# A change to a kernel

A Trainium2 kernel in Tile. Each change is traced through the code before it is run; then its result is given, and at the end why.

## The inputs

From the reference program:

~~~python
D_MODEL = 1024
BATCH = 1
SEQ = 256
DEPTH = 2
N_MIXERS = 2
N_CONV_LAYERS = (DEPTH + 1) // 2
N_ATTN_LAYERS = DEPTH // 2
N_HEADS = 16
HEAD_DIM = D_MODEL // N_HEADS
MOBA_BLOCK = 256
MOBA_TOP_K = 3
Q_CHUNK = 64
CONV_WIDTH = 31
D_FF = 4 * D_MODEL
N_MOD = 6
EPS = 1e-6
kernel_name = "hybrid_conv_moba_adaln_trunk"
_drawn_inputs = setup_inputs
def setup_inputs(seed: int = 0) -> dict:
    key = jax.random.key(seed)
    ks = iter(jax.random.split(key, 32))
    nrm = lambda shape, s: jax.random.normal(next(ks), shape, jnp.float32) * s
    D = D_MODEL
    return {
        "x": nrm((BATCH, SEQ, D), 1.0),
        "c": nrm((BATCH, D), 1.0),
        "ada_w": nrm((DEPTH, D, N_MOD * D), 0.5 * D ** -0.5),
        "ada_b": nrm((DEPTH, N_MOD * D), 0.02),
        "mix_norm_g": 1.0 + nrm((DEPTH, D), 0.1),
        "mlp_norm_g": 1.0 + nrm((DEPTH, D), 0.1),
        "conv_w_in": nrm((N_CONV_LAYERS, D, 2 * D), D ** -0.5),
        "conv_b_in": nrm((N_CONV_LAYERS, 2 * D), 0.02),
        "conv_dw": nrm((N_CONV_LAYERS, CONV_WIDTH, D), CONV_WIDTH ** -0.5),
        "conv_dw_b": nrm((N_CONV_LAYERS, D), 0.02),
        "conv_ln_g": 1.0 + nrm((N_CONV_LAYERS, D), 0.1),
        "conv_ln_b": nrm((N_CONV_LAYERS, D), 0.02),
        "conv_w_out": nrm((N_CONV_LAYERS, D, D), D ** -0.5),
        "conv_b_out": nrm((N_CONV_LAYERS, D), 0.02),
        "attn_w_qkv": nrm((N_ATTN_LAYERS, D, 3 * D), D ** -0.5),
        "attn_q_norm_g": 1.0 + nrm((N_ATTN_LAYERS, HEAD_DIM), 0.1),
        "attn_k_norm_g": 1.0 + nrm((N_ATTN_LAYERS, HEAD_DIM), 0.1),
        "attn_w_o": nrm((N_ATTN_LAYERS, D, D), D ** -0.5),
        "mlp_w1": nrm((DEPTH, D, D_FF), D ** -0.5),
        "mlp_w2": nrm((DEPTH, D_FF, D), D_FF ** -0.5),
    }
def setup_inputs(seed=0):
    import zlib
    import numpy as np
    out = dict(_drawn_inputs(seed))
    spreads = {}
    factors = {'conv_b_in': 8.0,
     'conv_dw_b': 7.632,
     'conv_ln_b': 8.0,
     'conv_b_out': 8.0,
     'attn_q_norm_g': 8.0,
     'attn_k_norm_g': 6.435}
    for name, (base, spread) in spreads.items():
        noise = np.random.default_rng([zlib.crc32(name.encode()), seed]).standard_normal(out[name].shape)
        drawn = base * np.exp(spread * noise) if base else spread * noise
        out[name] = __import__('jax').numpy.asarray(drawn.astype(out[name].dtype))
    for name, factor in factors.items():
        out[name] = (out[name] * factor).astype(out[name].dtype)
    return out
~~~

## The kernel

This version passes the check below. Parts that the changes do not touch are left out, as marked.

~~~python
from contextlib import ExitStack
import concourse.bass as bass
import concourse.tile as tile
from concourse import mybir
from concourse.masks import make_identity
from concourse._compat import with_exitstack
F32 = mybir.dt.float32
F32R = mybir.dt.float32r
I32 = mybir.dt.int32
AF = mybir.ActivationFunctionType
OP = mybir.AluOpType
AX = mybir.AxisListType
P = 128
S = 256
D = 1024
KT = D // P
FF = 4096
H = 16
DH = 64
TAPS = 31
EPS = 1e-6
NE = S + 2
PE_CONV = (2, 3, 4, 5, 6, 7)
DVE_CONV = (0, 1)
@with_exitstack
def trunk(ctx, tc, x, c, ada_w, ada_b, mix_g, mlp_g, w_in, b_in, dw, dw_b, ln_g, ln_b, w_out, b_out,
          w_qkv, qn_g, kn_g, w_o, w1, w2, out):
    nc = tc.nc
    sy, act, dve, pool, pe = nc.sync, nc.scalar, nc.vector, nc.gpsimd, nc.tensor
    ctx.enter_context(tc.manual_schedule(engines={mybir.EngineType.PE}))
    const = ctx.enter_context(tc.tile_pool(name="const", bufs=1))
    wp = ctx.enter_context(tc.tile_pool(name="wp", bufs=3))
    work = ctx.enter_context(tc.tile_pool(name="work", bufs=3))
    small = ctx.enter_context(tc.tile_pool(name="small", bufs=4))
    mmp = ctx.enter_context(tc.tile_pool(name="mmp", bufs=4, space=bass.MemoryType.PSUM))
    axp = ctx.enter_context(tc.tile_pool(name="axp", bufs=3, space=bass.MemoryType.PSUM))
    dram = ctx.enter_context(tc.tile_pool(name="dram", bufs=6, space=bass.MemoryType.DRAM))
    def aux(name):
        return axp.tile([P, 512], F32, name=name, tag="ax")
    def held(name):
        return axp.tile([P, 512], F32, name=name, tag="a1", bufs=1)
    def mm_bank(name):
        return mmp.tile([P, 512], F32, name=name, tag="mm")
# ... lines 44 to 46 left out
    def at(d, f):
        later.append((clock[0] + d, f))
# ... lines 49 to 61 left out
    cp = cctx.enter_context(tc.tile_pool(name="conv", bufs=1))
    sp = cctx.enter_context(tc.tile_pool(name="start", bufs=1))
    kctx = ExitStack()
    kp_ = kctx.enter_context(tc.tile_pool(name="keep", bufs=4))
    ident = const.tile([P, P], F32, name="ident")
    make_identity(nc, ident)
# ... lines 68 to 70 left out
    def stage(name, parts, eng):
        rows = sp.tile([P, P], F32, name=name + "r")
# ... lines 73 to 82 left out
    def stage_t(name, rows):
        n = rows.shape[0]
        ps = aux("vt")
        pe.transpose(ps[:, :n], rows, ident[:n, :n])
        cols[name] = const.tile([P, n], F32, name=name)
        dve.tensor_copy(cols[name], ps[:, :n])
    def V(name, i=0, n=1):
# ... lines 90 to 96 stand in the diff
    dve.memset(warm, 0.0)
    act.activation(warm, warm, AF.Sigmoid)
    rows_b = stage("vb", [("mix", v128(mix_g), 16), ("adab", v128(ada_b), 96)], act)
# ... lines 100 to 111 stand in the diff
    pool.memset(onesD, 1.0 / D)
    hsel = const.tile([P, 32], F32, name="hsel")
    pool.memset(hsel, 0.0)
    for h in range(2):
        pool.memset(hsel[h * DH:(h + 1) * DH, h:h + 1], 1.0 / DH)
    xT = const.tile([P, KT, S], F32, name="xT")
    xh = const.tile([P, KT, NE], F32R, name="xh")
    xl = const.tile([P, KT, NE], F32R, name="xl")
    pool.memset(xh[:, :, S:].bitcast(F32), 0.0)
    pool.memset(xl[:, :, S:].bitcast(F32), 0.0)
    rs_ext = const.tile([P, NE], F32, name="rs_ext")
    pool.memset(rs_ext, 1.0)
    mod = const.tile([P, 2, 6, KT], F32, name="mod")
    gm = const.tile([P, 2, 2, KT], F32, name="gm")
    ones32 = const.tile([P, 32], F32, name="ones32")
# ... lines 127 to 132 stand in the diff
        i = small.tile([P, 16], I32, name="rsq_i", tag="rsq_i")[:, :n]
        dve.tensor_scalar(i, v.bitcast(I32), 1, None, op0=OP.logical_shift_right)
        dve.tensor_scalar(y.bitcast(I32), i, -1.0, float(0x5F3759DF), op0=OP.mult, op1=OP.add)
        for _ in range(3):
            dve.tensor_mul(t, y, y)
            dve.scalar_tensor_tensor(t, t, -0.5, v, op0=OP.mult, op1=OP.mult)
            dve.scalar_tensor_tensor(y, t, 1.5, y, op0=OP.add, op1=OP.mult)
        return y
    def raw():
        return wp.tile([P, 2048], F32, name="raw", bufs=5)
    def load(src):
        r = raw()
        sy.dma_start(r, src)
        return r
    def split(r, pool_kt=3, parts=1):
        wh = wp.tile([P, 2048], F32R, name="wh")
        wl = wp.tile([P, 2048], F32R, name="wl")
        n = 2048 // parts
        for a in range(0, 2048, n):
            act.copy(wh[:, a:a + n], r[:, a:a + n])
            m = a + n - 256 * pool_kt
            dve.tensor_sub(wl[:, a:m], r[:, a:m], wh[:, a:m].bitcast(F32))
            if pool_kt:
                pool.tensor_tensor(wl[:, m:a + n], r[:, m:a + n], wh[:, m:a + n].bitcast(F32), op=OP.subtract)
        return wh, wl
    def kmajor(src):
        return src.rearrange("(k p) n -> p k n", p=P)
    def mm3(ps, wh, wl, ah, al, start, stop, **kw):
        pe.matmul(ps, wh, ah, start=start, stop=False, **kw)
        pe.matmul(ps, wh, al, start=False, stop=False, **kw)
        pe.matmul(ps, wl, ah, start=False, stop=stop, **kw)
        tick()
# ... lines 165 to 175 left out
    def ada_q(l, v, q, r):
        r = r.rearrange("p (k n) -> p k n", k=KT)
        ps = aux("ada")
        for k in range(KT):
            g = k % 4
            pe.matmul(ps[32 * g:32 * g + 32, 0:256], cond[:, k, :], r[:, k, :], start=(k < 4), stop=(k >= 4),
                      tile_position=(0, 32 * g), skip_group_check=True)
        rs = work.tile([P, 256], F32, name="ada_s", bufs=2)
        act.copy(rs, ps[:, :256])
        def fin():
            pc = aux("adac")
# ... lines 187 to 190 left out
    def gemv4(ps, vec32, r, first, last):
        for g in range(4):
            pe.matmul(ps[32 * g:32 * g + 32, 0:256], vec32, r[:, 256 * g:256 * g + 256], start=first, stop=last,
                      tile_position=(0, 32 * g), skip_group_check=True)
    def gemv4_copy(ps):
        rs = work.tile([P, 256], F32, name="ada_s", bufs=2)
        act.copy(rs, ps[:, :256])
        return rs
    def gemv4_cols(rs):
        pc = aux("adac")
        for i in range(2):
            pe.matmul(pc[:, 4 * i:4 * i + 4], rs[:, i * P:(i + 1) * P], sel4, start=True, stop=True)
        return pc[:, :8].rearrange("p (i g) -> p g i", i=2)
    def colsum(vec, put, d=16):
        ps = aux("cs")
        for g in range(4):
            pe.matmul(ps[32 * g:32 * g + 32, 0:256], ones32, vec[:, 256 * g:256 * g + 256], start=True, stop=True,
                      tile_position=(0, 32 * g), skip_group_check=True)
        rs = gemv4_copy(ps)
        at(d, lambda: put(gemv4_cols(rs)))
    ada_ps = {}
    def ada_load(l, v, kp):
        return load(kmajor(ada_w[l, 2 * kp * P:(2 * kp + 2) * P, v * D:(v + 1) * D]))
    def ada_pe(l, v, kp, r, bank=held):
        if kp == 0:
            ada_ps[l, v] = bank("ada")
        for j in range(2):
            gemv4(ada_ps[l, v], cond[:, 2 * kp + j, :], r[:, 1024 * j:1024 * j + 1024],
                  kp == 0 and j == 0, kp == 3 and j == 1)
# ... lines 220 to 226 stand in the diff
        for c0 in (0, 512):
            a = ada_ps[l, v][:, c0:c0 + 512]
            for j in range(2):
                k = 2 * kp + j
                w = r[:, 1024 * j + c0:1024 * j + c0 + 512]
                if k == 0:
                    dve.tensor_scalar(a, w, cond[:, k, 0:1], None, op0=OP.mult)
                else:
                    dve.scalar_tensor_tensor(a, w, cond[:, k, 0:1], a, op0=OP.mult, op1=OP.add)
# ... lines 236 to 264 stand in the diff
        for j in range(4):
            sy.dma_start(Dr[32 * j:32 * j + (8 if j < 3 else 7), :], dw[0, j::4, :])
        dwr = sp.tile([TAPS, len(DVE_CONV), P], F32, name="dwr")
        pool.dma_start(dwr, dw[0].rearrange("t (i p) -> t i p", p=P)[:, :len(DVE_CONV), :])
        return Dr, dwr
    def conv_consts(Dr, dwr):
        T = work.tile([P, D], F32, name="Tq", tag="ada_a", bufs=2)
        dve.transpose(T, Dr)
        dve.tensor_copy(dq.rearrange("p a (g q) -> p (a g) q", g=4), T.rearrange("p (n q) -> p n q", q=32)[:, :, :8])
        ps = aux("dwp")
        for i in DVE_CONV:
            pe.transpose(ps[:, TAPS * i:TAPS * (i + 1)], dwr[:, i, :], ident[:TAPS, :TAPS])
        n = len(DVE_CONV)
        dve.tensor_copy(dwT.rearrange("p a b -> p (a b)"), ps[:, :n * TAPS])
    UT = {}
    def glu(i, psa, psg, ba, bg):
        sg = cp.tile([P, S], F32, name="sg", bufs=3)
        act.activation(sg, psg, AF.Sigmoid, bias=bg)
        UT[i] = cp.tile([P, 288], F32, **({"name": "u", "bufs": 3} if i in PE_CONV else {"name": f"u{i}"}))
# ... lines 284 to 315 stand in the diff
        if t == 0:
            dve.tensor_scalar(v, u[:, 0:S], dwT[:, i, 0:1], V("dw_b", i), op0=OP.mult, op1=OP.add)
        else:
            dve.scalar_tensor_tensor(v, u[:, t:t + S], dwT[:, i, t:t + 1], v, op0=OP.mult, op1=OP.add)
    def load_q(v, q):
        return load(kmajor(ada_w[0, :, v * D + q * 256:v * D + (q + 1) * 256]))
    def load_in(kp, hf):
        r = kp_.tile([P, 2048], F32, name="keep") if hf == 0 else raw()
        for j in range(2):
            sy.dma_start(r[:, 1024 * j:1024 * j + 1024].rearrange("p (a n) -> p a n", a=2),
# ... lines 326 to 337 stand in the diff
    def in_mm(kp, wh, wl, outs):
        ns = (0, 4, 1, 5, 2, 6, 3, 7)
        order = [(n, j) for n in ns for j in range(2)] if kp == 3 else [(n, j) for j in range(2) for n in ns]
        for m, (n, j) in enumerate(order):
            i = 2 * kp + j
            o = 1024 * j + n * P
            mm3(outs[n], wh[:, o:o + P], wl[:, o:o + P], xh[:, i, :S], xl[:, i, :S],
                start=(i == 0 and n % 2 == 0), stop=(i == KT - 1), skip_group_check=True)
            if m % 2 == 1:
                aside(1)
    banks = [mm_bank("ci") for _ in range(4)]
# ... lines 349 to 364 stand in the diff
            fin()
            for i in (2 * q, 2 * q + 1):
                put_h1(i)
        at(3, go)
    shw = cp.tile([P, D], F32, name="shw")
    def shift_h(q):
        fin = ada_q(0, 0, q, rq[0, q])
        def go():
            fin()
            for i in (2 * q, 2 * q + 1):
                put_h2(i)
            for c0 in (0, 512):
                a = shw[:, c0:c0 + 512]
                for j in range(2):
                    k = 2 * q + j
                    w = keep[q][:, 1024 * j + c0:1024 * j + c0 + 512]
                    m = mod[:, 0, 0, k:k + 1]
                    if k == 0:
                        dve.tensor_scalar(a, w, m, None, op0=OP.mult)
                    else:
                        dve.scalar_tensor_tensor(a, w, m, a, op0=OP.mult, op1=OP.add)
        at(3, go)
    lw = None
    for kp in range(4):
        if kp < 3:
# ... lines 390 to 413 stand in the diff
    bias0 = const.tile([P, 2, 4], F32, name="bias0")
    vT, box = {}, {}
    def shares(pc):
        for a in range(2):
            dve.tensor_add(bias0[:, a].rearrange("p (a b) -> p a b", a=2), pc[:, 2 * a:2 * a + 2],
                           V("b_in", 8 * a, 4).rearrange("p (a b) -> p a b", a=2))
        kctx.close()
        vp = box["vp"] = cctx.enter_context(tc.tile_pool(name="convw", bufs=1))
        vt = vp.tile([P, KT, S], F32, name="vT")
        for i in range(KT):
            vT[i] = vt[:, i, :]
        for i in (0, 1, 2, 3):
            glu(i, ev[:, i, :], ev[:, 4 + i, :], bias0[:, 0, i:i + 1], bias0[:, 1, i:i + 1])
# ... lines 427 to 435 stand in the diff
        if kp == 0:
# ... lines 437 to 442 stand in the diff
    r = {}
    for kp in range(4):
        r[2, kp] = ada_load(0, 2, kp)
    wo.append(split(w_out_load(2), 5))
    fin = {}
    def ada0(v, kp):
# ... lines 449 to 523 stand in the diff
        gb = small.tile([P, KT], F32, name="gb")
        dve.tensor_mul(gb, mod[:, 0, 2, :], V("b_out", 0, 8))
        for i in range(KT):
# ... lines 527 to 536 stand in the diff
        else:
            q = work.tile([P, S], F32, name="nsq")
            act.activation(q, xT[:, i, :], AF.Square)
            (pool if i < 6 else dve).tensor_tensor(acc, acc, q, op=OP.add)
        g = gm[:, l, m, i:i + 1]
        act.activation(xh[:, i, :S], xT[:, i, :], AF.Copy, scale=g)
        dve.scalar_tensor_tensor(xl[:, i, :S], xT[:, i, :], g, xh[:, i, :S].bitcast(F32), op0=OP.mult, op1=OP.subtract)
    def norm_shift(l, v):
        sh = mod[:, l, v, :]
        act.copy(xh[:, :, S], sh)
        dve.tensor_sub(xl[:, :, S], sh, xh[:, :, S].bitcast(F32))
    def norm_scale(acc):
        box = []
        def sums():
            ps = aux("nss")
            for t in range(2):
                pe.matmul(ps[:, t:t + 1], acc[:, t * P:(t + 1) * P], onesD, start=True, stop=True)
            v = small.tile([P, 2], F32, name="nv")
            dve.tensor_scalar(v, ps[:, :2], EPS, None, op0=OP.add)
            box.append(rsqrt(v, 2))
        def spread():
            ps = aux("nrs")
            for t in range(2):
                pe.transpose(ps[:, t * P:(t + 1) * P], box[0][:, t:t + 1].to_broadcast([P, P]), ident)
            dve.tensor_copy(rs_ext[:, :S], ps[:, :S])
        at(14, sums)
        at(34, spread)
    def kouter(src, ah, al, gate, l, m, ready=()):
        banks = [mm_bank("ko") for _ in range(4)]
        o8 = [b[:, j * S:(j + 1) * S] for b in banks for j in range(2)]
        for kp in range(4):
            wh, wl = ready[kp] if kp < len(ready) else split(load(kmajor(src[2 * kp * P:(2 * kp + 2) * P, :])))
# ... lines 569 to 571 left out
            for n, j in nj:
                i = 2 * kp + j
                o = 1024 * j + n * P
                mm3(o8[n], wh[:, o:o + P], wl[:, o:o + P], ah[:, i, :], al[:, i, :],
                    start=(i == 0 and n % 2 == 0), stop=(i == KT - 1), skip_group_check=True)
        acc = work.tile([P, S], F32, name="acc", bufs=2)
        norm_shift(l, 3)
        for n in range(KT):
            dve.scalar_tensor_tensor(xT[:, n, :], o8[n], gate[:, n:n + 1], xT[:, n, :], op0=OP.mult, op1=OP.add)
            norm_prep(l, m, n, acc)
        norm_scale(acc)
    kouter(w_out[0], yh, yl, mod[:, 0, 2, :], 0, 1, wo)
    cctx.close()
    def evict(ps, t):
        dve.tensor_mul(t, ps[:, :NE], rs_ext)
# ... lines 587 to 598 stand in the diff
            o = 256 * k
            mm3(p5[:, :NE], wh[:, o:o + P], wl[:, o:o + P], xh[:, k, :], xl[:, k, :], start=(k == 0), stop=(k == KT - 1))
        for f in range(4):
            finish(ps[f], f)
        finish(p5, 4)
        return w5
    def mlp(l, slots):
# ... lines 606 to 608 left out
        with tc.tile_pool(name=f"mlp{l}", bufs=1) as mp:
            sh = mp.tile([P, FF // P, S], F32R, name="sh")
            sl = mp.tile([P, FF // P, S], F32R, name="sl")
            def finish(ps, f):
                t = mp.tile([P, NE], F32, name="tx", bufs=3)
                evict(ps, t)
                s = mp.tile([P, S], F32, name="s2", bufs=4)
                act.activation(s, t[:, :S], AF.Relu, bias=t[:, S:S + 1])
                act.activation(s, s, AF.Square)
                dve.tensor_copy(sh[:, f, :], s)
                dve.tensor_sub(sl[:, f, :], s, sh[:, f, :].bitcast(F32))
            def w1_split(b):
                return split(load(kmajor(w1[l, :, b * 256:(b + 1) * 256])), 5 if l == 0 else 4)
# ... lines 622 to 624 left out
            for b in range(2, FF // 256):
                wh, wl = w1_split(b) if b > 2 else w5
# ... lines 627 to 635 left out
            def put_out(n):
                po = aux("ot")
# ... lines 638 to 645 left out
            for b in range(D // 256):
                ps = [mm_bank("m2") for _ in range(2)]
                for kc in range(4):
                    wh, wl = split(load(kmajor(w2[l, kc * D:(kc + 1) * D, b * 256:(b + 1) * 256])), 5 if l == 0 else 4)
# ... lines 650 to 671 left out
    slots = [[] for _ in range(32)]
    for half, vs in enumerate(seq):
        fs = [lambda l=l, v=v, q=q: ada_dve(l, v, q) for l, v in vs for q in range(4)]
        for n, f in enumerate(fs):
            slots[(1 if half == 0 else 15) + n * 15 // len(fs)].append(f)
    mlp(0, slots)
    with tc.tile_pool(name="attn", bufs=1) as ap:
# ... lines 679 to 682 left out
        for a, w, base in ((0, 128, 0), (128, 256, 128)):
            pool.affine_select(dist[:, a:a + w], dist[:, a:a + w], pattern=[[-1, w]], base=base, channel_multiplier=1,
                               compare_op=OP.is_ge, fill=-1e30)
        slopes = ap.tile([P, H], F32, name="slopes")
        for h in range(H):
            pool.memset(slopes[:, h:h + 1], 2.0 ** (-8.0 * (h + 1) / H))
        oh = ap.tile([P, KT, S], F32R, name="oh")
        ol = ap.tile([P, KT, S], F32R, name="ol")
        qt = (slice(0, 128), slice(128, 384))
# ... lines 692 to 698 stand in the diff
                self.k = [ap.tile([P, S], F32, name="k", bufs=4) for _ in range(2)]
                st = aux("st")
                for z, dst in ((0, self.q), (1, self.k)):
                    for j in range(2):
                        t = tx[z, j]
                        sq = ap.tile([P, S], F32, name="asq", bufs=4)
                        act.activation(sq, t[:, :S], AF.Square, bias=t[:, S:S + 1])
                        g = 2 * z + j
                        pe.matmul(st[32 * g:32 * g + 32, :S], hsel, sq, start=True, stop=True,
                                  tile_position=(0, 32 * g), skip_group_check=True)
                        dve.tensor_scalar(dst[j], t[:, :S], t[:, S:S + 1], None, op0=OP.add)
                self.sr = ap.tile([P, S], F32, name="sr", bufs=2)
                act.copy(self.sr, st[:, :S])
            def norms(self):
                st = aux("stt")
                for tt in range(2):
                    pe.transpose(st[:, tt * P:(tt + 1) * P], self.sr[:, tt * P:(tt + 1) * P], ident)
                vs = small.tile([P, 16], F32, name="vs")
                dve.tensor_scalar(vs.rearrange("p (g t h) -> p t g h", g=4, t=2),
                                  st[:, :S].rearrange("p (t g h) -> p t g h", t=2, g=4)[:, :, :, 0:2], EPS, None,
                                  op0=OP.add)
                self.r = rsqrt(vs, 16)
                self.rb = ap.tile([P, 8, DH], F32, name="rb", bufs=2)
                dve.tensor_copy(self.rb, self.r[:, 8:16, None].to_broadcast([P, 8, DH]))
            def values(self):
# ... lines 724 to 730 left out
                self.vt = ap.tile([P, 4, P], F32, name="vt", bufs=2)
                act.copy(self.vt.rearrange("p a b -> p (a b)"), pvt)
            def keys(self):
# ... lines 734 to 740 left out
            def scores(self, j):
                hd = 4 * self.b + 2 * j
                bias = ap.tile([P, 2, 384], F32, name="bias", bufs=2)
                ss = [aux("ss") for _ in range(2)]
                q, k = self.q[j], self.k[j]
                for tt in range(2):
                    for h in range(2):
                        hs = slice(h * DH, (h + 1) * DH)
                        pe.matmul(ss[h][:, qt[tt]], q[hs, tt * P:(tt + 1) * P], k[hs, 0:(tt + 1) * P],
                                  start=(tt == 0), stop=(tt == 1), skip_group_check=True)
                p = self.p[j] = ap.tile([P, 2, 384], F32, name="p", bufs=2)
                mx = small.tile([P, 4], F32, name="mx")
                sm = small.tile([P, 4], F32, name="sm")
                for h in range(2):
                    pool.tensor_tensor(bias[:, h], dist, slopes[:, hd + h:hd + h + 1].to_broadcast([P, 384]), op=OP.mult)
                    for tt in range(2):
                        o = 4 * j + 2 * tt + h
                        dve.scalar_tensor_tensor(p[:, h, qt[tt]], ss[h][:, qt[tt]], self.r[:, o:o + 1],
                                                 bias[:, h, qt[tt]], op0=OP.mult, op1=OP.add)
                for tt in range(2):
                    dve.tensor_reduce(mx[:, 2 * tt:2 * tt + 2], p[:, :, qt[tt]], axis=AX.X, op=OP.max, negate=True)
                    for h in range(2):
                        o = 2 * tt + h
                        act.activation(p[:, h, qt[tt]], p[:, h, qt[tt]], AF.Exp, bias=mx[:, o:o + 1],
                                       accum_out=sm[:, o:o + 1])
                dve.reciprocal(sm, sm)
                for h in range(2):
                    for tt in range(2):
                        o = 2 * tt + h
                        dve.tensor_scalar(p[:, h, qt[tt]], p[:, h, qt[tt]], sm[:, o:o + 1], None, op0=OP.mult)
            def turn(self, j):
                self.pT[j] = ap.tile([P, 2, 384], F32, name="pT", bufs=2)
                for h in range(2):
                    pt = aux("pt")
                    for n in range(3):
# ... lines 776 to 789 stand in the diff
                dve.tensor_sub(ol[:, i, :], ps, oh[:, i, :].bitcast(F32))
        for b in range(4):
            hb = Heads(b)
            def take(ps, n):
                t = hb.tx[n // 2, n % 2] = ap.tile([P, NE], F32, name="tqkv", bufs=8)
                evict(ps, t)
            def qkv_split(z):
                return split(load(kmajor(w_qkv[0, :, z * D + b * 256:z * D + (b + 1) * 256])), 5)
            if b == 0:
                w5 = four(qkv_split, "qkv", take)
            for z in range(2 if b == 0 else 0, 3):
# ... lines 801 to 814 stand in the diff
                        o = 256 * k + P * j
                        mm3(ps[:, :NE], wh[:, o:o + P], wl[:, o:o + P], xh[:, k, :], xl[:, k, :],
# ... lines 817 to 823 stand in the diff
_OUTS = [((1, 256, 1024), "float32")]
def kernel(**inputs):
    import numpy as np
    import concourse.bacc as bacc
    from concourse.bass_utils import run_bass_kernel_spmd
# ... lines 829 to 834 left out
    for i, (shape, dtype) in enumerate(_OUTS):
# ... lines 836 to 840 left out
~~~

## The check

Each version is built for the chip and then run in the instruction-level simulator with its race detector on. The run must end, and the outputs must be finite and agree with the reference within bounds. A version can fail by a data race, a semaphore race, a deadlock, NaN or inf, wrong values, a read of memory that it has not written, or a refusal by the build. The simulator fills memory that was never written with NaN and refuses most reads of bytes that still belong to an earlier tile. Tile gives a tile its slot at its first write; tiles of one tag take their slots in the order in which the code first writes them, while other ready work may be reordered; a deadlock over slots is found when the kernel is built.

## Change 1, to the kernel above

~~~diff
--- before.py
+++ after.py
@@ -90,7 +90,7 @@
         t, at_ = VEC[name]
         return cols[t][:, at_ + i:at_ + i + n]
     rows_a = stage("va", [("c", v128(c), 8)], sy)
-    xt = sp.tile([P, 2 * 1136], F32, name="xt", tag="xt")[:, :2 * D].rearrange("p (t d) -> p t d", t=2)
+    xt = sp.tile([P, 2 * 1152], F32, name="xt", tag="xt")[:, :2 * D].rearrange("p (t d) -> p t d", t=2)
     for t in range(2):
         sy.dma_start(xt[:, t], x[0, t * P:(t + 1) * P, :])
     warm = small.tile([P, 1], F32, name="warm")
@@ -100,12 +100,12 @@
     cond = const.tile([P, KT, 32], F32, name="cond")
     dve.memset(cond, 0.0)
     stage_t("va", rows_a)
-    stage_t("vb", rows_b)
     csig = small.tile([P, KT], F32, name="csig")
     act.activation(csig, V("c", 0, KT), AF.Sigmoid)
     dve.tensor_mul(cond[:, :, 0], V("c", 0, KT), csig)
-    ones4 = const.tile([P, P], F32, name="ones4")
-    pool.memset(ones4, 1.0 / 512)
+    stage_t("vb", rows_b)
+    ones2 = const.tile([P, P], F32, name="ones2")
+    pool.memset(ones2, 1.0 / S)
     ones1 = const.tile([P, 1], F32, name="ones1")
     pool.memset(ones1, 1.0)
     onesD = const.tile([P, 1], F32, name="onesD")
@@ -127,6 +127,7 @@
     pool.memset(ones32, 1.0)
     sel4 = const.tile([P, 4], F32, name="sel4")
     sel = const.tile([P, 32], F32, name="sel")
+    pool.tensor_copy(sel4, ident[:, 0:P:32])
     def rsqrt(v, n):
         y = small.tile([P, 16], F32, name="rsq_y", tag="rsq_y")[:, :n]
         t = small.tile([P, 16], F32, name="rsq_t", tag="rsq_t")[:, :n]
@@ -220,7 +221,7 @@
         if kp == 3:
             rs = gemv4_copy(ada_ps[l, v])
             return lambda: ada_store(l, v, 0, KT, gemv4_cols(rs))
-    def ada_dve(l, v, kp):
+    def ada_dve(l, v, kp, d=32):
         r = ada_load(l, v, kp)
         if kp == 0:
             ada_ps[l, v] = work.tile([P, D], F32, name="ada_a", bufs=2)
@@ -236,29 +237,34 @@
         def fin():
             colsum(ada_ps[l, v], lambda ps: ada_store(l, v, 0, KT, ps))
         if kp == 3:
-            at(32, fin)
-    xg = cp.tile([P, 2 * 1136], F32, name="xg")
+            at(d, fin)
+    xg = cp.tile([P, 2 * 1152], F32, name="xg")
     xnT = xg[:, :KT * S].rearrange("p (k s) -> p k s", k=KT)
     dq = cp.tile([P, KT, 32], F32, name="dq")
     dwT = cp.tile([P, len(DVE_CONV), TAPS], F32, name="dwT")
     def start_x():
+        for t in range(2):
+            for i in range(0, KT, 4):
+                ps = aux("xtp")
+                for j in range(4):
+                    pe.transpose(ps[:, j * P:(j + 1) * P], xt[:, t, (i + j) * P:(i + j + 1) * P], ident)
+                (act.copy if i else dve.tensor_copy)(xT[:, i:i + 4, t * P:(t + 1) * P],
+                                                     ps.rearrange("p (a b) -> p a b", a=4))
+    def token_factors():
         ssq = small.tile([P, 2], F32, name="ssq0")
-        junk = xg
         for t in range(2):
-            act.activation(junk[:, t * D:(t + 1) * D], xt[:, t], AF.Square, accum_out=ssq[:, t:t + 1])
+            act.activation(xg[:, t * D:(t + 1) * D], xt[:, t], AF.Square, accum_out=ssq[:, t:t + 1])
         v0 = small.tile([P, 2], F32, name="v0")
         dve.tensor_scalar(v0, ssq, 1.0 / D, EPS, op0=OP.mult, op1=OP.add)
         r0 = rsqrt(v0, 2)
-        for i in range(0, KT, 2):
-            ps = aux("xtp")
-            for j in range(2):
-                for t in range(2):
-                    pe.transpose(ps[:, j * S + t * P:j * S + (t + 1) * P], xt[:, t, (i + j) * P:(i + j + 1) * P], ident)
-            act.copy(xT[:, i:i + 2, :].rearrange("p a b -> p (a b)"), ps)
-        ps = held("r0b")
-        for t in range(2):
-            pe.transpose(ps[:, t * P:(t + 1) * P], r0[:, t:t + 1].to_broadcast([P, P]), ident)
-        return ps
+        def spread():
+            ps = aux("r0b")
+            for t in range(2):
+                pe.transpose(ps[:, t * P:(t + 1) * P], r0[:, t:t + 1].to_broadcast([P, P]), ident)
+            dve.tensor_copy(r0x, ps[:, :S])
+            for i in range(KT):
+                pool.tensor_tensor(xnT[:, i, :], xT[:, i, :], r0x, op=OP.mult)
+        at(20, spread)
     def conv_loads():
         Dr = sp.tile([P, D], F32, name="Dr")
         pool.memset(Dr, 0.0)
@@ -284,32 +290,37 @@
         pool.memset(UT[i][:, 0:TAPS - 1], 0.0)
         dve.scalar_tensor_tensor(UT[i][:, TAPS - 1:TAPS - 1 + S], psa, ba, sg, op0=OP.add, op1=OP.mult)
         if i in PE_CONV:
-            du = dram.tile([P, 288], F32, name="du")
-            act.dma_start(du[:, :286], UT[i][:, :286])
+            pool.memset(UT[i][:, TAPS - 1 + S:], 0.0)
+            du = dram.tile([32, 4, 288], F32, name="du")
+            sy.dma_start(du.rearrange("c g x -> g c x"), UT[i])
             UT[i] = du
     GW = {}
     def conv_load(i):
         du = UT[i]
         n = PE_CONV.index(i)
         if n == 2:
-            box["G"] = sp.tile([P, 2 * 1136], F32, name="G2", tag="xt")
-        G = (box["G"] if n in (2, 3) else xg)[:, 1136 * (n % 2):1136 * (n % 2 + 1)].rearrange("p (g x) -> p g x", g=4)
-        pool.memset(G[96:128, :, 283:284], 0.0)
-        for j in range(4):
-            w = 284 if j < 3 else 283
-            sy.dma_start(G[32 * j:32 * j + 32, :, :w], du.rearrange("(g c) x -> c g x", g=4)[:, :, j:j + w])
+            box["G"] = sp.tile([P, 2 * 1152], F32, name="G2", tag="xt")
+        G = (box["G"] if n in (2, 3) else xg)[:, 1152 * (n % 2):1152 * (n % 2 + 1)]
+        flat = du.rearrange("c g x -> c (g x)")
+        src = bass.AP(tensor=flat.tensor, offset=flat.offset, ap=[[1, 4]] + [list(a) for a in flat.ap])
+        sy.dma_start(G[:, :1148], src[:, :, :1148])
+        G = G.rearrange("p (g x) -> p g x", g=4)
         W = work.tile([P, D], F32, name="W", tag="ada_a", bufs=2).rearrange("p (g q m) -> p g q m", g=4, q=8)
         pool.tensor_tensor(W, dq[:, i].rearrange("p (g q) -> p g q", g=4)[:, :, :, None].to_broadcast([P, 4, 8, 32]),
                            sel[:, None, None, :].to_broadcast([P, 4, 8, 32]), op=OP.mult)
         GW[i] = G, W
-    def conv_mm(i, taps):
+    def conv_mm(i, taps, centre=None):
         G, W = GW[i]
         ps = mm_bank("cv")
         for q in range(8):
             for g in range(4):
                 pe.matmul(ps[32 * g:32 * g + 32, :S], W[:, g, q, :], G[:, g, 4 * q:4 * q + S],
                           start=(q == 0), stop=(q == 7), tile_position=(0, 32 * g))
-        act.activation(vT[i], ps[:, :S], AF.Identity, bias=V("dw_b", i))
+        if centre is None:
+            act.activation(vT[i], ps[:, :S], AF.Identity, bias=V("dw_b", i))
+        else:
+            dve.scalar_tensor_tensor(vT[i], ps[:, :S], V("dw_b", i), centre, op0=OP.add, op1=OP.subtract)
+            about(i)
         aside(taps)
     def conv_tap(i, t):
         u, v = UT[i], vT[i]
@@ -326,12 +337,13 @@
                          w_in[0, (2 * kp + j) * P:(2 * kp + j + 1) * P, :].rearrange("p (a n) -> p a n", a=2)
                          [:, :, 512 * hf:512 * hf + 512])
         return r
+    r0x = sp.tile([P, S], F32, name="r0x")
     def put_h1(i):
         g = gm[:, 0, 0, i:i + 1]
-        act.activation(xh[:, i, :S], xnT[:, i, :], AF.Copy, scale=g)
-        dve.scalar_tensor_tensor(xl[:, i, :S], xnT[:, i, :], g, xh[:, i, :S].bitcast(F32), op0=OP.mult, op1=OP.subtract)
+        act.activation(xh[:, i, :S], xT[:, i, :], AF.Copy, scale=g)
+        dve.scalar_tensor_tensor(xl[:, i, :S], xT[:, i, :], g, xh[:, i, :S].bitcast(F32), op0=OP.mult, op1=OP.subtract)
     def put_h2(i):
-        h = sp.tile([P, S], F32, name="h", bufs=3)
+        h = sp.tile([P, S], F32, name="h", bufs=2)
         dve.tensor_scalar(h, xnT[:, i, :], gm[:, 0, 0, i:i + 1], mod[:, 0, 0, i:i + 1], op0=OP.mult, op1=OP.add)
         act.copy(xh[:, i, :S], h)
         dve.tensor_sub(xl[:, i, :S], h, xh[:, i, :S].bitcast(F32))
@@ -349,16 +361,13 @@
     half = [b[:, j * S:(j + 1) * S] for b in banks for j in range(2)]
     rq = {(1, 0): load_q(1, 0)}
     keep = [load_in(0, 0)]
-    r0ps = start_x()
+    start_x()
     ada_q(0, 1, 0, rq[1, 0])()
-    dve.tensor_copy(sel4, ident[:, 0:P:32])
-    dve.tensor_add(sel, ident[:, 0:32], ident[:, 32:64])
-    dve.tensor_add(sel, sel, ident[:, 64:96])
-    dve.tensor_add(sel, sel, ident[:, 96:128])
-    for i in range(KT):
-        dve.tensor_mul(xnT[:, i, :], xT[:, i, :], r0ps[:, :S])
-        if i < 2:
-            put_h1(i)
+    for i in range(2):
+        put_h1(i)
+    pool.tensor_tensor(sel, ident[:, 0:32], ident[:, 32:64], op=OP.add)
+    pool.tensor_tensor(sel, sel, ident[:, 64:96], op=OP.add)
+    pool.tensor_tensor(sel, sel, ident[:, 96:128], op=OP.add)
     def scale_h(q):
         fin = ada_q(0, 1, q, rq[1, q])
         def go():
@@ -390,24 +399,28 @@
             rq[1, kp + 1] = load_q(1, kp + 1)
             keep.append(load_in(kp + 1, 0))
         else:
-            for q in range(4):
+            for q in range(3):
                 rq[0, q] = load_q(0, q)
+            r_h1 = load_in(0, 1)
+            rq[0, 3] = load_q(0, 3)
         wh, wl = split(keep[kp], 0 if kp < 2 else 3, 2 if kp < 2 else 1)
         if kp < 3:
             scale_h(kp + 1)
         else:
-            shift_h(0)
-            at(8, lambda: shift_h(1))
+            at(4, lambda: shift_h(0))
+            at(14, lambda: shift_h(1))
         in_mm(kp, wh, wl, half)
         if kp == 0:
+            token_factors()
             rows_c = stage("vc", [("b_in", v128(b_in), 16), ("dw_b", v128(dw_b), 8), ("ln_g", v128(ln_g), 8),
                                   ("ln_b", v128(ln_b), 8), ("b_out", v128(b_out), 8), ("mlp", v128(mlp_g), 16),
                                   ("qn", qn_g, 1), ("kn", kn_g, 1)], pool)
             lw = conv_loads()
-    w_h1 = split(load_in(0, 1), 2, 2)
-    ev = sp.tile([P, 2 * 1136], F32, name="ev", tag="xt")[:, :2 * D].rearrange("p (n s) -> p n s", n=8)
+    w_h1 = split(r_h1, 2, 2)
+    ev = sp.tile([P, 2 * 1152], F32, name="ev", tag="xt")[:, :2 * D].rearrange("p (n s) -> p n s", n=8)
     for b in (0, 2, 1, 3):
-        (act.copy if b % 2 else dve.tensor_copy)(ev[:, 2 * b:2 * b + 2, :].rearrange("p a b -> p (a b)"), banks[b])
+        dve.tensor_tensor(ev[:, 2 * b:2 * b + 2, :], banks[b].rearrange("p (a s) -> p a s", a=2),
+                          r0x[:, None, :].to_broadcast([P, 2, S]), op=OP.mult)
     banks = [mm_bank("ci") for _ in range(4)]
     half2 = [b[:, j * S:(j + 1) * S] for b in banks for j in range(2)]
     stage_t("vc", rows_c)
@@ -427,9 +440,9 @@
         for i in (2, 3):
             conv_load(i)
         behind.extend(lambda i=i, t=t: conv_tap(i, t) for i in DVE_CONV for t in range(TAPS))
-    at(1, lambda: shift_h(2))
-    at(8, lambda: shift_h(3))
-    at(18, lambda: colsum(shw, shares, 5))
+    at(4, lambda: shift_h(2))
+    at(20, lambda: shift_h(3))
+    at(26, lambda: colsum(shw, shares, 5))
     for kp in range(4):
         wh, wl = split(load_in(kp, 1), 5) if kp else w_h1
         in_mm(kp, wh, wl, half2)
@@ -437,6 +450,7 @@
             conv_consts(*lw)
     for i in range(4, 8):
         glu(i, half2[i - 4], half2[i], V("b_in", i), V("b_in", 8 + i))
+    act.activation(warm, warm, AF.Silu)
     def w_out_load(kp):
         return load(kmajor(w_out[0, 2 * kp * P:(2 * kp + 2) * P, :]))
     wo = [split(w_out_load(kp), 5) for kp in range(2)]
@@ -449,75 +463,87 @@
         fin[v] = ada_pe(0, v, kp, r[v, kp])
     vp = box["vp"]
     m0 = vp.tile([P, S], F32, name="m0")
-    accs = vp.tile([P, 2, S], F32, name="accs")
-    order = (2, 3, 4, 5, 0, 1, 6, 7)
+    order = (2, 3, 0, 1, 4, 5, 6, 7)
     lnsq = {}
-    def about(n):
-        i = order[n]
-        dve.tensor_sub(vT[i], vT[i], m0)
-        sq = lnsq[n] = vp.tile([P, S], F32, name="sq", bufs=3)
-        act.activation(sq, vT[i], AF.Square)
-        if 1 <= n < KT - 2:
-            for z, (src, prev) in enumerate(((vT[i], vT[order[0]]), (sq, lnsq[0]))):
-                pool.tensor_tensor(accs[:, z], prev if n == 1 else accs[:, z], src, op=OP.add)
+    vps = held("var")
+    def about(i):
+        lnsq[i] = vp.tile([P, S], F32, name="sq", bufs=4)
+        act.activation(lnsq[i], vT[i], AF.Square)
+    def sums(n):
+        for z, i in enumerate(order[n:n + 2]):
+            for g, src in ((2 * z, vT[i]), (2 * z + 1, lnsq[i])):
+                pe.matmul(vps[32 * g:32 * g + 32, :S], ones32, src, start=(n == 0), stop=(n == 6),
+                          tile_position=(0, 32 * g), skip_group_check=True)
     conv_load(4)
     conv_load(5)
+    for kp in range(2):
+        ada0(2, kp)
     conv_mm(2, 4)
     conv_load(6)
     conv_mm(3, 4)
     conv_load(7)
-    for kp in range(4):
-        ada0(2, kp)
+    ada0(2, 2)
+    mps = aux("mean")
+    for n in range(2):
+        pe.matmul(mps[:, :S], ones2, vT[order[n]], start=(n == 0), stop=(n == 1))
+    act.copy(m0, mps[:, :S])
+    ada0(2, 3)
     for kp in range(4):
         r[4, kp] = ada_load(0, 4, kp)
-    conv_mm(4, 6)
+    conv_mm(4, 8, m0)
     fin[2]()
-    conv_mm(5, 8)
-    conv_mm(6, 8)
-    mps = aux("mean")
-    for n in range(4):
-        pe.matmul(mps[:, :S], ones4, vT[order[n]], start=(n == 0), stop=(n == 3))
-    act.copy(m0, mps[:, :S])
+    for i in (2, 3):
+        dve.tensor_sub(vT[i], vT[i], m0)
+        about(i)
+    conv_mm(5, 12, m0)
     aside(100)
-    for n in range(6):
-        about(n)
-    conv_mm(7, 0)
-    for n in (6, 7):
-        about(n)
+    for i in (0, 1):
+        dve.tensor_sub(vT[i], vT[i], m0)
+        about(i)
+    conv_mm(6, 0, m0)
+    sums(0)
+    sums(4)
+    conv_mm(7, 0, m0)
+    sums(2)
     ada0(4, 0)
+    sums(6)
+    rs = gemv4_copy(vps)
     ada0(4, 1)
-    vps = mm_bank("var")
-    def stat(srcs, start, stop):
-        for z, src in enumerate(srcs):
-            for t in range(2):
-                pe.matmul(vps[:, 2 * z + t:2 * z + t + 1], src[:, t * P:(t + 1) * P], onesD,
-                          start=start and z == 0 and t == 0, stop=stop, skip_group_check=True)
-    stat((accs[:, 0], accs[:, 1]), True, False)
-    stat((vT[6], lnsq[6]), False, False)
-    stat((vT[7], lnsq[7]), False, True)
-    vv = small.tile([P, 8], F32, name="vv")
-    dve.tensor_copy(vv[:, 0:2], vps[:, 0:2])
-    dve.tensor_scalar(vv[:, 2:4], vps[:, 2:4], EPS, None, op0=OP.add)
-    dve.tensor_mul(vv[:, 4:6], vv[:, 0:2], vv[:, 0:2])
-    dve.tensor_sub(vv[:, 6:8], vv[:, 2:4], vv[:, 4:6])
-    rl = rsqrt(vv[:, 6:8], 2)
+    pc = aux("lnc")
+    for t in range(2):
+        pe.matmul(pc[:, 4 * t:4 * t + 4], rs[:, t * P:(t + 1) * P], sel4, start=True, stop=True)
     ada0(4, 2)
     ada0(4, 3)
+    pc = pc[:, :8].rearrange("p (t z m) -> p t z m", t=2, z=2)
+    vv = small.tile([P, 2, 2], F32, name="vv")
+    dve.tensor_copy(vv, pc[:, :, 0, :])
+    dve.tensor_add(vv, vv, pc[:, :, 1, :])
+    mean, var = small.tile([P, 2], F32, name="mean"), small.tile([P, 2], F32, name="lnv")
+    dve.tensor_scalar(mean, vv[:, :, 0], 1.0 / D, None, op0=OP.mult)
+    dve.tensor_scalar(var, vv[:, :, 1], 1.0 / D, EPS, op0=OP.mult, op1=OP.add)
+    m2 = small.tile([P, 2], F32, name="m2")
+    dve.tensor_mul(m2, mean, mean)
+    dve.tensor_sub(var, var, m2)
+    rl = rsqrt(var, 2)
+    mps = aux("mps")
+    for t in range(2):
+        pe.transpose(mps[:, t * P:(t + 1) * P], mean[:, t:t + 1].to_broadcast([P, P]), ident)
+    mb = vp.tile([P, S], F32, name="mb")
+    act.copy(mb, mps[:, :S])
     rps = aux("rps")
     for t in range(2):
-        pe.transpose(rps[:, t * P:(t + 1) * P], vv[:, t:t + 1].to_broadcast([P, P]), ident)
-    for t in range(2):
-        pe.transpose(rps[:, S + t * P:S + (t + 1) * P], rl[:, t:t + 1].to_broadcast([P, P]), ident)
+        pe.transpose(rps[:, t * P:(t + 1) * P], rl[:, t:t + 1].to_broadcast([P, P]), ident)
     fin[4]()
     lp = cctx.enter_context(tc.tile_pool(name="lnout", bufs=1))
     yh = lp.tile([P, KT, S], F32R, name="yh")
     yl = lp.tile([P, KT, S], F32R, name="yl")
     for i in range(KT):
-        dve.tensor_sub(vT[i], vT[i], rps[:, :S])
-        dve.tensor_mul(vT[i], vT[i], rps[:, S:])
+        pool.tensor_tensor(vT[i], vT[i], mb, op=OP.subtract)
+        dve.tensor_mul(vT[i], vT[i], rps[:, :S])
         act.activation(vT[i], vT[i], AF.Silu, bias=V("ln_b", i), scale=V("ln_g", i))
         dve.tensor_copy(yh[:, i, :], vT[i])
         dve.tensor_sub(yl[:, i, :], vT[i], yh[:, i, :].bitcast(F32))
+    act.activation(warm, warm, AF.Exp)
     gqk = const.tile([P, 1], F32, name="gqk")
     dve.scalar_tensor_tensor(gqk, V("qn"), DH ** -0.5, V("kn"), op0=OP.mult, op1=OP.mult)
     def residual_bias():
@@ -527,10 +553,7 @@
             dve.tensor_scalar(xT[:, i, :], xT[:, i, :], gb[:, i:i + 1], None, op0=OP.add)
     at(16, residual_bias)
     for kp in range(4):
-        r[3, kp] = ada_load(0, 3, kp)
-    for kp in range(4):
-        at(4 + 8 * kp, lambda kp=kp: ada0(3, kp))
-    at(32, lambda: fin[3]())
+        at(2 + 6 * kp, lambda kp=kp: ada_dve(0, 3, kp, 8))
     def norm_prep(l, m, i, acc):
         if i == 0:
             act.activation(acc, xT[:, i, :], AF.Square)
@@ -587,12 +610,13 @@
     def four(splits, name, finish):
         w = [splits(b) for b in range(2)]
         ps = [mm_bank(name) for _ in range(4)]
-        for k in range(KT):
-            for f in range(4):
-                o = 256 * k + P * (f % 2)
-                wh, wl = w[f // 2]
-                mm3(ps[f][:, :NE], wh[:, o:o + P], wl[:, o:o + P], xh[:, k, :], xl[:, k, :],
-                    start=(k == 0), stop=(k == KT - 1))
+        kf = [(k, f) for k in range(4) for f in range(3)] + [(k, 3) for k in range(4)]
+        kf += [(k, f) for k in range(4, KT) for f in range(4)]
+        for k, f in kf:
+            o = 256 * k + P * (f % 2)
+            wh, wl = w[f // 2]
+            mm3(ps[f][:, :NE], wh[:, o:o + P], wl[:, o:o + P], xh[:, k, :], xl[:, k, :],
+                start=(k == 0), stop=(k == KT - 1))
         wh, wl = w5 = splits(2)
         p5 = held(name)
         for k in range(KT):
@@ -692,7 +716,6 @@
         class Heads:
             def __init__(self, b):
                 self.b, self.tx, self.p, self.pT = b, {}, {}, {}
-                self.po = None
             def stats(self):
                 tx = self.tx
                 self.q = [ap.tile([P, S], F32, name="q", bufs=4) for _ in range(2)]
@@ -776,14 +799,12 @@
                         pe.transpose(pt[:, n * P:(n + 1) * P], self.p[j][:, h, n * P:(n + 1) * P], ident)
                     act.copy(self.pT[j][:, h], pt[:, :384])
             def product(self, j):
-                if j == 0:
-                    self.po = held("po")
-                ps = self.po[:, j * S:(j + 1) * S]
+                ps = aux("po")[:, :S]
                 for n in range(2):
                     for h in range(2):
                         hs = slice(h * DH, (h + 1) * DH)
                         pT = self.pT[j][:, h, 0:256] if n == 0 else self.pT[j][:, h, 256:384]
-                        pe.matmul(ps[hs, n * P:], self.vt[:, 2 * j + n, hs], pT, start=(j == 0 and n == 0),
+                        pe.matmul(ps[hs, n * P:], self.vt[:, 2 * j + n, hs], pT, start=(n == 0),
                                   stop=(n == 1), skip_group_check=True)
                 i = 2 * self.b + j
                 act.copy(oh[:, i, :], ps)
@@ -801,14 +822,14 @@
                 wh, wl = qkv_split(z) if b else w5
                 if z == 2:
                     e = 1.25 if b == 3 else 1
-                    at(6, hb.stats)
-                    at(12 * e, hb.norms)
-                    at(23 * e, hb.keys)
-                    at(24 * e, hb.values)
+                    at(9, hb.stats)
+                    at(15, hb.norms)
+                    at(15 + 13 * e, hb.keys)
+                    at(15 + 14 * e, hb.values)
                     for j in range(2):
-                        at((28 + 10 * j) * e, lambda hb=hb, j=j: hb.scores(j))
-                        at((49 + 18 * j) * e, lambda hb=hb, j=j: hb.turn(j))
-                        at((55 + 18 * j) * e, lambda hb=hb, j=j: hb.product(j))
+                        at(15 + (18 + 10 * j) * e, lambda hb=hb, j=j: hb.scores(j))
+                        at(15 + (39 + 18 * j) * e, lambda hb=hb, j=j: hb.turn(j))
+                        at(15 + (45 + 18 * j) * e, lambda hb=hb, j=j: hb.product(j))
                 for j in range(0 if b else 1, 2):
                     ps = mm_bank("qkv")
                     for k in range(KT):
@@ -817,7 +838,7 @@
                             start=(k == 0), stop=(k == KT - 1))
                     take(ps, 2 * z + j)
         kouter(w_o[0], oh, ol, mod[:, 1, 2, :], 1, 1)
-    mlp(1, [[lambda q=q: ada_dve(1, 5, q)] for q in range(4)])
+    mlp(1, [[]] * 6 + [[lambda q=q: ada_dve(1, 5, q)] for q in range(4)])
 _INS = ["x", "c", "ada_w", "ada_b", "mix_norm_g", "mlp_norm_g", "conv_w_in", "conv_b_in", "conv_dw", "conv_dw_b",
         "conv_ln_g", "conv_ln_b", "conv_w_out", "conv_b_out", "attn_w_qkv", "attn_q_norm_g", "attn_k_norm_g",
         "attn_w_o", "mlp_w1", "mlp_w2"]
~~~

### Trace

1. The hunks, in order.
- `xt`, `xg`, `G2`, `ev`: 2·1136 to 2·1152 floats (tag "xt").
- `stage_t("vb")` moves after `cond`; `ones4` becomes `ones2` = 1/S.
- `sel4` is written early on `pool`; `ada_dve` gains `d`.
- `start_x` reordered; new `token_factors` and `spread` write `r0x` and `xnT`.
- `glu`: tail memset of `UT[i]`; `du` becomes [32, 4, 288], stored by `sy`.
- `conv_load`: one DMA with a hand-built source; the memset of `G[96:128, :, 283:284]` is removed. `conv_mm` gains `centre`.
- `put_h1` reads `xT`; `h` has 2 bufs; `sel` is built on `pool`.
- Load order, `at` delays; `ev` is scaled by `r0x`.
- LayerNorm statistics through `held("var")`, `sums`, `sel4`, `mb`; two `warm` activations.
- `ada_dve(0, 3, ...)` on tag "ada_a".
- `four` order; `product` on `aux("po")`; attention delays; `mlp(1)` slots.

2. The store to `du`. `du.rearrange("c g x -> g c x")` is [4, 32, 288], walked in the order of the 128 partitions of `UT[i]`: partition 32g + c goes to `du[c, g, :]`. Is any source column unwritten? The memsets cover 0:30 and 286:288, and `scalar_tensor_tensor` covers 30:286. All 288 are written, so the 128·288 = 36864 elements of `du` are filled.

3. The load into `G`. `flat` has dims [[1152, 32], [1, 1152]]; `src` prepends [1, 4]; the slice keeps 1148. Partition 32j + c, column y reads element j + 1152c + y. The largest is 3 + 1152·31 + 1147 = 36862, below 36864, so it stays in bounds. The stepping is on the DRAM side, which the Trainium skill, "DMA: Bandwidth & Descriptors", names as the place for such blocking; a source may repeat.

4. What `conv_mm` reads. `G[:, g, 4q:4q + 256]`, q = 0..7, reaches x = 283, so y at most 288·3 + 283 = 1147, the last column loaded. Columns 1148..1151 are never read. The value is `du[c, g, j + x]` with j + x at most 286, inside row g. Index 286 arises for j = 3, q = 7 (tap 31); the tail memset makes it 0, which replaces the removed memset. No NaN enters.

5. `G` in `xg` against `xnT`. `conv_load(2)` and `(3)` run in `shares`, from `colsum` at delay 26 plus 5. The last `put_h2` is queued by `shift_h(3)` at delay 20, with `go` 3 later, at 23. The reads of `xnT` are traced first, and both are in the tile `xg`, so each DMA waits on the reads of the bytes that it overwrites.

6. `start_x`. For t = 0, i = 0, slot j holds feature block j of tokens 0..127, copied to `xT[:, 0:4, 0:128]`; i = 4 fills blocks 4..7; t = 1 fills 128:256. Each `ps` has one reader. `xT` is complete before `put_h1(0)`.

7. Timing of `r0x` and `xnT`. One `mm3` is one `tick()`; `in_mm` holds 16. Taking the loop start as 0, `token_factors` runs at 16 and `spread` at 36. `shift_h(0)` is queued at 48 for 52, its `put_h2` at 55; `ev` reads `r0x` at 64. Both follow `spread`. Does `put_h2(0)` at 55 overwrite `xh` too early? kp = 3 reads blocks 6 and 7 only; `shift_h(1)` at 62 writes 2 and 3 at 65. In the second half (start 64), blocks 4, 5 are written at 71 for use at 96, and blocks 6, 7 at 87 for use at 112. Blocks 2, 3 are used from 80. All are in time, provided the omitted lines 44 to 61 fire `at` as named.

8. Values of the first half. `xh + xl` = xT·g; the product is scaled per token by `r0x[:, None, :]` at eviction, and the shift share comes through `shw`. The factor is per token, so it commutes with the sum over features. The eviction has one PSUM input, `banks[b]`, and `r0x` in SBUF.

9. Tag "raw", 5 slots. At kp = 3 the order is rq[0,0], rq[0,1], rq[0,2], `r_h1`, rq[0,3]: five tiles. The earlier rq[1,3] is read in `scale_h(3)`, before them. `load_in(1, 1)` can take the slot that `shift_h(0)` frees, and that matmul stands earlier on PE. Later: `wo[0]`, `wo[1]` are split at once; four r[2, kp] plus `w_out_load(2)` make five; r[4, kp] are loaded after all `ada0(2, ·)` are traced. `wh` has 3 slots and `wo` holds three. No cycle.

10. Tag "a1", one slot. `vps = held("var")` is created early and first written in `sums(0)`, before `ada0(4, 0)`, while its last write `sums(6)` comes after `ada0(4, 0)`. If `ada0` used `held`, PE would wait on itself. The printed `def ada0(v, kp):` is at line 448 and its body, `fin[v] = ada_pe(0, v, kp, r[v, kp])`, at 449, with no `bank` argument; the default is `bank=held`. So at kp = 0 `ada_ps[l, v] = bank("ada")` is a tile of tag "a1", `bufs=1`.

11. Following that slot. `ada0(2, 0)` takes it; `ada0(2, 3)` ends with `gemv4_copy`, which releases it. `sums(0)` then gives it to `vps`. PE order from there: `sums(0)`, `sums(4)`, `conv_mm(7)`, `sums(2)`, `ada0(4, 0)`, `sums(6)`. The first `gemv4` of `ada0(4, 0)` writes a new "a1" tile and needs the only slot. `vps` releases it only after `sums(6)` and `rs = gemv4_copy(vps)`. PE is under `tc.manual_schedule(engines={mybir.EngineType.PE})`, so `sums(6)` is not moved ahead of `ada0(4, 0)`; the Trainium skill, "PSUM — Partial Sum Buffer", states that matmuls start and complete in program order. The ada matmul waits for the release of `vps`, the release waits for `sums(6)`, and `sums(6)` stands behind the ada matmul. In the passing code `vps` was `mm_bank("var")`, another tag, so this cycle is new.

12. Tag "sq", 4 slots. First writes: 4, 2, 3, 5, then 0, 1 and 6, before any `sums`. `lnsq[0]` needs a release by `sums(0)` or `sums(4)`; these come after `conv_mm(6)` on PE, whose matmuls need no ACT work. `sums(0)` frees 2 and 3, `sums(4)` frees 4 and 5, serving 0, 1, 6, 7. That closes.

13. Remaining places. `sums` starts each quadrant once (n = 0), and quadrants are separate zero regions; `sel4` picks rows 0, 32, 64, 96, giving [t, z, m] as rearranged. `product` sets `start` per head on quadrants 0–1 and 2–3 of a fresh bank. `four` uses one bank per f with k ascending. `mb` is in SBUF, legal for `pool`. `ada_dve(0, 3, 3, 8)` fires at 20, its sums at 28 and store at 44, before `norm_shift(l, 3)` at 64. The SBUF total cannot be formed from the printed lines.

14. Weighing. The data paths close: the new DMA by step 4, the timing by steps 5 and 7. The cycle on tag "a1" in step 11 holds on every schedule that keeps PE in the written order, and a deadlock over slots is found at the build, ahead of any run-time fault. The forecast is a deadlock; the residual doubt is whether the manual schedule lets `sums(6)` pass the waiting matmul.

Verdict before the run: it deadlocks (chance of passing: 14 in 100).

### Result

The version deadlocked.

~~~text
DeadlockException: Deadlock detected!
Tile ada_1378 (needed by I-1379, InstMatmult from kernel.py::194) is waiting for a slot of tag 'a1' of pool 'axp' (bufs=1); all of that tag's slots are held by var_1032.
Tile raw_1814 (needed by I-1815, InstDMACopy from kernel.py::146) is waiting for a slot of tag 'raw' (without tag= or offset=, a tile's tag is its name) of pool 'wp' (bufs=5); all of that tag's slots are held by raw_1161, raw_1163, raw_1165, raw_1167, raw_1701.
Tile wh_1703 (needed by I-1705, InstTensorCopy from kernel.py::153) is waiting for a slot of tag 'wh' (without tag= or offset=, a tile's tag is its name) of pool 'wp' (bufs=3); all of that tag's slots are held by wh_1004, wh_1011, wh_1026.
If the tiles on a line above must be live at the same time, raise bufs= for their tag or give some of them another tag.
  line 858, in kernel: with tile.TileContext(nc) as tc:
~~~

## Trying a fix

Steps 10 and 11 found this: ada_1378, needed by I-1379 at line 194, is the 'a1' tile of `ada0(4, 0)`, and var_1032 is `vps = held("var")`. The raw_1814 and wh_1703 lines likely follow from the blocked PE. `vps` needs a bank outside 'a1'.

~~~diff
--- before.py
+++ after.py
@@ -466,5 +466,5 @@
     order = (2, 3, 0, 1, 4, 5, 6, 7)
     lnsq = {}
-    vps = held("var")
+    vps = mm_bank("var")
     def about(i):
         lnsq[i] = vp.tile([P, S], F32, name="sq", bufs=4)
~~~

Tag "mm" has 4 slots. At `sums(0)` the new tile can take the bank of `conv_mm(3)`, already evicted, and `conv_mm(7)` that of `conv_mm(4)`; `rs = gemv4_copy(vps)` frees it before `kouter` asks for four. PSUM stays at 4 + 3 + 1 banks. The ada sums keep "a1" to themselves. The remaining risk is a fault the deadlock hid: SBUF space, the hand-built source, or the left-out scheduling lines. A pass is likelier than not. Chance of passing: 82 in 100.

The patched version passed the check.

The run confirms that moving `vps` to tag "mm" removes the deadlock, and that the 'raw' and 'wh' waits were consequences; the patched version was not run on a chip. The patch cures the fault for the check. It gives up one of the four "mm" banks from `sums(0)` to `gemv4_copy(vps)`. "The ada sums keep "a1" to themselves" is false: `p5 = held(name)` in `four` takes that tag too, later.

## Why change 1 failed

The rule comes from the code and the message: a tag with `bufs=1` gives its slot to a second tile only after the last access of the first, and PE keeps the written order under `tc.manual_schedule`. Before the change `vps` was `mm_bank("var")`, so `ada0(4, 0)` on the default `bank=held` met no open accumulation on its tag.

On a chip. The build stops while the instructions are being ordered, so no program exists and nothing reaches a chip.

The trace in hindsight. Steps 10 and 11 decided it and hold. The first run settles the doubt in step 14: the manual schedule did not let `sums(6)` pass the waiting matmul. The message also lists 'raw' and 'wh', which step 9 closed; the patched version keeps both unchanged and passes, so neither forms a cycle of its own. Two statements elsewhere are false without touching the verdict. Step 1 puts `xg` under tag "xt", but `xg` has no `tag=` and is a tile of its own in pool "conv". Step 12 says that the matmuls of `conv_mm(6)` need no ACT work, but they need an "mm" bank that an ACT copy in `conv_mm(2)` or another eviction frees, and data that passed through the sigmoid in `glu`; all of that work precedes the squares in question, so tag "sq" still closes. The clock counts in steps 5, 7 and 13 rested on the left-out code behind `at` and `tick`. The trace named no second fault, and the run of the patched version showed none.

To carry over. When a change moves a PSUM accumulator onto a tag with `bufs=1` while PE keeps the written order, list every other tile of that tag, including those taken through default arguments such as `bank=held`. Check that none is first written on PE between the accumulator's first and last matmul, and that none written earlier still needs, for its last access, a PE instruction behind the accumulator's first matmul.
